# A change to a kernel

A Trainium2 kernel in raw Bass. Each change is traced through the code before it is run; then its result is given, and at the end why.

## The inputs

From the reference program:

~~~python
D_MODEL = 1024
BATCH = 1
SEQ = 4096
DEPTH = 1
DEC_BATCH = 1
DEC_SEQ = 64
PAST_LEN = 512
CHUNK = 64
GROUP_W = D_MODEL // 4
D_MIX = 4 * GROUP_W
N_SPLITS = 11
IN_COLS = N_SPLITS * GROUP_W
CONV_A_W = 3
CONV_B_W = 31
POOL_WINDOWS = (2, 4, 8, 16)
POOL_GROUPS = len(POOL_WINDOWS)
POOL_CH = GROUP_W // POOL_GROUPS
POOL_HIST = max(POOL_WINDOWS) - 1
N_MEM = 256
MEM_HEADS = 4
MEM_HEAD_DIM = GROUP_W // MEM_HEADS
EPS = 1e-6
kernel_name = 'hymba_conv_pool_memory_streaming_encoder'
_drawn_inputs = setup_inputs
def setup_inputs(seed: int = 0) -> dict:
    key = jax.random.key(seed)
    ks = jax.random.split(key, 24)
    f = jnp.float32
    nrm = lambda k, shape, scale: jax.random.normal(k, shape, f) * scale
    return {
        'x_prompt': nrm(ks[0], (BATCH, SEQ, D_MODEL), 1.0),
        'x_sample': nrm(ks[1], (DEC_BATCH, DEC_SEQ, D_MODEL), 1.0),
        'mem_prompt': nrm(ks[2], (BATCH, N_MEM, D_MODEL), 1.0),
        'state_conv_a': nrm(ks[3], (DEPTH, DEC_BATCH, CONV_A_W - 1, GROUP_W), 1.0),
        'state_conv_b': nrm(ks[4], (DEPTH, DEC_BATCH, CONV_B_W - 1, GROUP_W), 1.0),
        'state_pool': nrm(ks[5], (DEPTH, DEC_BATCH, POOL_HIST, GROUP_W), 1.0),
        'cache_mem_k': nrm(ks[6], (DEPTH, DEC_BATCH, N_MEM, MEM_HEADS, MEM_HEAD_DIM), 1.0),
        'cache_mem_v': nrm(ks[7], (DEPTH, DEC_BATCH, N_MEM, MEM_HEADS, MEM_HEAD_DIM), 1.0),
        'norm_g': 1.0 + nrm(ks[8], (DEPTH, D_MODEL), 0.05),
        'w_in': nrm(ks[9], (DEPTH, D_MODEL, IN_COLS), D_MODEL ** -0.5),
        'conv_a_w': nrm(ks[10], (DEPTH, CONV_A_W, GROUP_W), CONV_A_W ** -0.5),
        'conv_b_w': nrm(ks[11], (DEPTH, CONV_B_W, GROUP_W), CONV_B_W ** -0.5),
        'conv_b_bias': nrm(ks[12], (DEPTH, GROUP_W), 0.02),
        'ln_b_g': 1.0 + nrm(ks[13], (DEPTH, GROUP_W), 0.05),
        'ln_b_b': nrm(ks[14], (DEPTH, GROUP_W), 0.02),
        'pool_w': nrm(ks[15], (DEPTH, POOL_GROUPS, POOL_CH, POOL_CH), POOL_CH ** -0.5),
        'pool_bias': nrm(ks[16], (DEPTH, GROUP_W), 0.02),
        'pool_scale': 1.0 + nrm(ks[17], (DEPTH, GROUP_W), 0.1),
        'mem_norm_g': 1.0 + nrm(ks[18], (DEPTH, D_MODEL), 0.05),
        'w_mem_k': nrm(ks[19], (DEPTH, D_MODEL, GROUP_W), D_MODEL ** -0.5),
        'w_mem_v': nrm(ks[20], (DEPTH, D_MODEL, GROUP_W), D_MODEL ** -0.5),
        'w_out': nrm(ks[21], (DEPTH, D_MIX, D_MODEL), D_MIX ** -0.5),
        'final_norm_g': 1.0 + nrm(ks[22], (D_MODEL,), 0.05),
    }
def setup_inputs(seed=0):
    import zlib
    import numpy as np
    out = dict(_drawn_inputs(seed))
    spreads = {}
    factors = {'state_pool': 2.917,
     'conv_b_bias': 8.0,
     'ln_b_g': 5.349,
     'ln_b_b': 21.346,
     'pool_bias': 8.0,
     'state_conv_a': 2.729,
     'cache_mem_k': 3.6,
     'cache_mem_v': 2.778,
     'pool_scale': 3.488}
    for name, (base, spread) in spreads.items():
        noise = np.random.default_rng([zlib.crc32(name.encode()), seed]).standard_normal(out[name].shape)
        drawn = base * np.exp(spread * noise) if base else spread * noise
        out[name] = __import__('jax').numpy.asarray(drawn.astype(out[name].dtype))
    for name, factor in factors.items():
        out[name] = (out[name] * factor).astype(out[name].dtype)
    return out
~~~

## The kernel

This version passes the check below. Parts that the changes do not touch are left out, as marked.

~~~python
from contextlib import ExitStack
import concourse.bass as bass
from concourse import mybir
F32 = mybir.dt.float32
F32R = mybir.dt.float32r
F16 = mybir.dt.float16
BF16 = mybir.dt.bfloat16
I32 = mybir.dt.int32
ACT = mybir.ActivationFunctionType
ALU = mybir.AluOpType
AX = mybir.AxisListType
P = 128
D = 1024
KT = D // P
GW = 256
CT = GW // P
# ... lines 17 to 20 left out
CHUNKS = SEQ // N
LAST = CHUNKS - 1
TA, TB, HP = 3, 31, 15
HA, HB = TA - 1, TB - 1
HEADS, HD, NMEM = 4, 64, 256
PAIRS, MT = HEADS // 2, NMEM // P
WINDOWS = (2, 4, 8, 16)
EPS = 1e-6
HALF = 512
# ... lines 30 to 32 left out
SLOTS = ["b_a", "b_v", "x_q", "c_u", "a_c", "a_x", "a_b", "a_g", "mix", "b_g", "zf", "c_g", "x_g",
         "zb", "t0", "t1", "t2", "t3"]
# ... lines 35 to 39 left out
    FIRST += [f"w{_n + AHEAD}"] if _n + AHEAD < NG else []
FIRST += ["zb", "n0", "n1", "n2", "n3"]
NFIRST = len(FIRST)
# ... lines 43 to 49 stand in the diff
MAGIC = 0x5F3759DF
NEWTON = 3
RSQRT = 4 + 2 * NEWTON
# ... lines 53 to 56 left out
def encoder_program(nc, x_prompt, x_sample, mem_prompt, state_conv_a, state_conv_b, state_pool,
# ... lines 58 to 62 left out
    with ctx:
        def sb(name, shape, dt=F32):
            return ctx.enter_context(nc.sbuf_tensor(name, shape, dt))
        def sem(name):
# ... lines 67 to 76 stand in the diff
        y_lo = sb("y_lo", [P, KT, N], F32R)
        xb = sb("xb", [P, D])
        ob = sb("ob", [P, 2, D])
        kt_hi = sb("kt_hi", [P, PAIRS, NMEM], F32R)
        kt_lo = sb("kt_lo", [P, PAIRS, NMEM], F32R)
        v_hi = sb("v_hi", [P, MT, PAIRS, 3 * HD], F32R)
        v_lo = sb("v_lo", [P, MT, PAIRS, 3 * HD], F32R)
        probs = sb("probs", [P, 2, 2, NMEM])
        kv = probs[:, :, :, :].rearrange("p b h m -> p b (h m)")
        pt_hi = sb("pt_hi", [P, 2, MT, N], F32R)
        pt_lo = sb("pt_lo", [P, 2, MT, N], F32R)
# ... lines 88 to 93 left out
        gate = sb("gate", [P, 3, CT, N])
        dq_hi = sb("dq_hi", [P, CT, N], F32R)
        dq_lo = sb("dq_lo", [P, CT, N], F32R)
# ... lines 97 to 113 stand in the diff
        tiny = sb("tiny", [P, CT])
        w_sq = sb("w_sq", [P, FT])
        w_exp = sb("w_exp", [P, FT])
# ... lines 117 to 129 left out
        U = [ctx.enter_context(nc.psum_tensor(f"u{b}", [P, HALF], F32)) for b in range(3)]
        sps = ctx.enter_context(nc.psum_tensor("sps", [P, 2, HALF], F32))
        qps = ctx.enter_context(nc.psum_tensor("qps", [P, 2, HALF], F32))
        ops = ctx.enter_context(nc.psum_tensor("ops", [P, HALF], F32))
# ... lines 134 to 137 left out
            def at(self, i, k):
                return i * self.per + k
        def signal(name, per=1):
            return Signal(name, per)
        def needed(value):
            return type(value) is not int or value > 0
        c_in, ident_ok, consts_ok, ctr, cev, pw_in, pw_ok = (
            signal(n) for n in ("c_in", "ident_ok", "consts_ok", "ctr", "cev", "pw_in", "pw_ok"))
        ramp_s, zero_ok, gf_in = signal("ramp_s"), signal("zero_ok"), signal("gf_in")
        mt_ready = signal("mt_ready")
        first_in = [signal(f"first_in{j}") for j in range(4)]
        w_in_ok = [signal(f"w_in_ok{g}") for g in range(NG)]
        gx_in, gm_in, gsq_ok, gx_ok, tiny_ok = (signal(n) for n in ("gx_in", "gm_in", "gsq_ok", "gx_ok", "tiny_ok"))
        wsq_ok, wscl_ok, whi_ok, wlo_ok = (signal(n) for n in ("wsq_ok", "wscl_ok", "whi_ok", "wlo_ok"))
        kw_in = [signal(f"kw_in{b}") for b in range(4)]
        mn_hi, mn_lo, kw_hi, kw_lo, kvp, kv_ok, kv_in, ktp, kt_h, kt_l, v_h, v_l = (
            signal(n) for n in ("mn_hi", "mn_lo", "kw_hi", "kw_lo", "kvp", "kv_ok", "kv_in", "ktp",
                                "kt_h", "kt_l", "v_h", "v_l"))
        st_in, stp, st_ok, stored_st = (signal(n) for n in ("st_in", "stp", "st_ok", "stored_st"))
        x_in = signal("x_in", 32)
        x_sq, x_v, x_scaled = signal("x_sq", 2), signal("x_v", 2 * RSQRT), signal("x_scaled", 2)
        h_hi_ok, h_lo_ok = signal("h_hi_ok", 4), signal("h_lo_ok", 4)
        u_ready = signal("u_ready", len(SLOTS))
        s_ready, pt_ready, pv_ready, o_piece = signal("s_ready", 2), signal("pt_ready", 2), signal("pv_ready", 2), signal("o_piece", PIECES)
        hist_ok, sig_ok, glu_ok, conv_step = signal("hist_ok", 3), signal("sig_ok"), signal("glu_ok"), signal("conv_step", 2 * TB)
        bn_s, ln_v, zt_ok, zs_ok, bg_ok, yb_ok = (
            signal("bn_s", 2), signal("ln_v", RSQRT + 2 * NEWTON), signal("zt_ok"),
            signal("zs_ok"), signal("bg_ok"), signal("yb_ok"))
        ac_ok, va_ok, conv_a, ag_ok, ya_ok = signal("ac_ok"), signal("va_ok"), signal("conv_a", 4 * CT), signal("ag_ok"), signal("ya_ok")
        cu_ok, win_ok, d_ok, d_hi, d_lo, mix_ok, cg_ok, yc_ok = (
            signal("cu_ok"), signal("win_ok", 4), signal("d_ok"), signal("d_hi"), signal("d_lo"),
            signal("mix_ok"), signal("cg_ok"), signal("yc_ok"))
        q_hi, q_lo, nmax_ok, exp_ok, rcp_ok, p_ok = (
# ... lines 171 to 178 stand in the diff
            if type(i) is int and i == 0:
                n = FIRST.index(name)
                return n + 1, U[n % 3]
            k = SLOTS.index(name)
            if type(i) is int and i == CHUNKS:
                return NFIRST + len(SLOTS) * (CHUNKS - 1) - 2 + k + 1, U[(NFIRST - 2 + k) % 3]
            return (i - 1) * len(SLOTS) + NFIRST + k + 1, U[(NFIRST + k) % 3]
        EMPTIED = {"b_a": (sig_ok, 1), "b_v": (glu_ok, 1), "x_q": (q_lo, 1), "c_u": (cu_ok, 1),
                   "a_c": (ac_ok, 1), "a_x": (va_ok, 1), "a_b": (conv_a, 4 * CT), "a_g": (ag_ok, 1),
                   "mix": (mix_ok, 1), "b_g": (bg_ok, 1), "zf": (zt_ok, 1), "c_g": (cg_ok, 1),
                   "x_g": (xg_ok, 1), "zb": (zs_ok, 1)}
        EMPTIED |= {f"w{g}": (wscl_ok, 3 * g + 1) for g in range(NG)}
        def emptied(i, name):
            if type(i) is int and i == 0:
# ... lines 193 to 198 left out
            else:
                k = SLOTS.index(name)
                order = SLOTS[:-2] if type(i) is int and i == CHUNKS else SLOTS
# ... lines 202 to 213 left out
        w_out_v = w_out[0].rearrange("(k p) (h c) -> h k p c", p=P, c=HALF)
        def pos(name):
            return ORDER.index(name) * CT
# ... lines 217 to 223 stand in the diff
            return w_raw(j).rearrange("p k c -> p (k c)")
        block = ctx.enter_context(nc.Block())
        @block.sync
        def _(sp):
# ... lines 228 to 230 left out
            def load_memory_weights(k):
                if k >= 4:
                    sp.wait_ge(kw_lo.sem, k - 3)
                sp.dma_start(raw[:, k % 4, 0:GW], w_mem_k[0, k * P:(k + 1) * P, :]).then_inc(kw_in[k % 4].sem, 16)
                sp.dma_start(raw[:, k % 4, GW:2 * GW], w_mem_v[0, k * P:(k + 1) * P, :]).then_inc(kw_in[k % 4].sem, 16)
# ... lines 236 to 245 left out
            sp.dma_start(gm[:, :], mem_norm_g[0].partition_broadcast(P)).then_inc(gm_in.sem, 16)
            load_split(2)
            load_split(3)
            sp.wait_ge(u_ready.sem, FIRST.index("t1") + 1)
# ... lines 250 to 262 left out
            for k in range(4, KT):
                load_memory_weights(k)
            sp.wait_ge(kw_lo.sem, KT)
            load_split(NG - 1)
            sp.wait_ge(kv_ok.sem, 2)
            for dst, off in ((new_k, 0), (new_v, GW)):
                sp.dma_start(dst[0, 0].rearrange("(t p) h d -> p t (h d)", p=P), kv[:, :, off:off + GW]).then_inc(kv_in.sem, 16)
            def store_states(k, outs):
                sp.wait_ge(st_ok.sem, 2 * k + 2)
                (a, b, c) = outs
# ... lines 273 to 296 stand in the diff
                            sp.dma_start(kv_s[:, :, off:off + GW], src[0, 0].rearrange("(t p) h d -> p t (h d)", p=P)).then_inc(kv_in.sem, 16)
                        sp.dma_start(z[0:HB, 0, :], state_conv_b[0, 0]).then_inc(st_in.sem, 16)
                        sp.dma_start(z[0:HP, 1, :], state_pool[0, 0]).then_inc(st_in.sem, 16)
                        sp.dma_start(yc[0:HA, 1, :], state_conv_a[0, 0]).then_inc(st_in.sem, 16)
                    if q == 8 and x_next is not None:
# ... lines 302 to 307 stand in the diff
                if type(i) is int and i >= LAST:
                    store_states(i - LAST, ((new_a_p, new_b_p, new_c_p), (new_a_s, new_b_s, new_c_s))[i - LAST])
# ... lines 310 to 312 left out
            def prompt_chunk(i, here, nxt, after):
                sync_chunk(i, N, [x_prompt[0, bass.ds(h, P), :] for h in here], [y_prompt[0, bass.ds(h, P), :] for h in here],
# ... lines 315 to 320 stand in the diff
            prompt_chunk(LAST - 1, [(LAST - 1) * N, (LAST - 1) * N + P], LAST * N + P, None)
            prompt_chunk(LAST, [LAST * N, LAST * N + P], None, None)
# ... lines 323 to 328 left out
        def _(pe):
            def three(out, a_hi, a_lo, b_hi, b_lo, first, last):
                nc.tensor.matmul(out, a_hi, b_hi, start=first, stop=False)
                nc.tensor.matmul(out, a_hi, b_lo, start=False, stop=False)
                return nc.tensor.matmul(out, a_lo, b_hi, start=False, stop=last)
            def transposes(i, names, j, rows=xb):
                m = j[1]
                pe.wait_ge(x_scaled.sem, j[0] + 1)
                for h, name in enumerate(names):
# ... lines 338 to 340 left out
                    _, bank = slot(i, name)
# ... lines 342 to 344 left out
                    ins.then_inc(u_ready.sem, 1)
            def weight_sums(g):
# ... lines 347 to 349 left out
                _, bank = slot(0, f"w{g}")
                nc.tensor.matmul(bank[:, 0:CT], ones[:, :], tiny[:, :], start=True, stop=False)
                pe.wait_ge(wsq_ok.sem, CT * (g + 1))
                nc.tensor.matmul(bank[:, 0:CT], ones[:, :], w_sq[:, CT * g:CT * g + CT], start=False,
                                 stop=True).then_inc(u_ready.sem, 1)
            def project(i, n, name):
# ... lines 356 to 358 left out
                _, bank = slot(i, name)
                if name == ORDER[0]:
                    pe.wait_ge(h_lo_ok.sem, h_lo_ok.at(i, 4 if n == N else 2))
                for c in range(CT):
                    if type(i) is int and i == 0:
# ... lines 364 to 368 left out
                ins.then_inc(u_ready.sem, 1)
            def scores(i, n, p):
                nt = len(tiles(n))
                if p == 0:
                    pe.wait_ge(q_lo.sem, q_lo.at(i, 1))
                    if not (type(i) is int and i == 0):
                        pe.wait_ge(r_ok.sem, r_ok.at(i, -2))
# ... lines 376 to 385 left out
            def probs_t(i, n, p):
                nt = len(tiles(n))
                if p == 0:
                    if not (type(i) is int and i == 0):
                        pe.wait_ge(r_ok.sem, r_ok.at(i, 0))
# ... lines 391 to 399 left out
                ins.then_inc(pt_ready.sem, 1)
# ... lines 401 to 412 left out
            def mix(i, n):
# ... lines 414 to 416 left out
                _, bank = slot(i, "mix")
                pe.wait_ge(d_lo.sem, d_lo.at(i, 1))
                if type(i) is int and i == 0:
# ... lines 420 to 423 left out
                ins.then_inc(u_ready.sem, 1)
            def z_rows(i, n):
# ... lines 426 to 428 left out
                _, bank = slot(i, "zf")
                pe.wait_ge(conv_step.sem, conv_step.at(i, 2 * TB))
                for t, t0, m in tiles(n):
                    for c in range(CT):
                        ins = nc.tensor.transpose(bank[0:m, t * GW + c * P:t * GW + (c + 1) * P],
                                                  z[:, c, t0:t0 + m], ident[:, :])
                ins.then_inc(u_ready.sem, 1)
            def z_back(i, n):
                free = emptied(i, "zb")
                if free:
                    pe.wait_ge(*free)
                _, bank = slot(i, "zb")
                pe.wait_ge(zt_ok.sem, zt_ok.at(i, 1))
                for t, t0, m in tiles(n):
                    for c in range(CT):
                        ins = nc.tensor.transpose(bank[:, c * N + t0:c * N + t0 + m],
                                                  zt[0:m, t, c * P:(c + 1) * P], ident[0:m, 0:m])
                ins.then_inc(u_ready.sem, 1)
            def out_half(i, n, half, nxt=None):
                banks = sps if half == 0 else qps
                if half == 0:
                    pe.wait_ge(exp_ok.sem, exp_ok.at(i, 4 if n == N else 2))
                else:
                    pe.wait_ge(pt_lo_ok.sem, pt_lo_ok.at(i, 4))
                for a in range(KT):
# ... lines 454 to 461 stand in the diff
                    ins.then_inc(o_piece.sem, 1)
                    if half == 1 and a == 5 and type(i) is int and i == LAST:
                        keys_t(1)
                    if nxt and a == 5:
                        transposes(i, *nxt)
            def keys_t(k):
                if k == 0:
                    pe.wait_ge(kv_ok.sem, 2)
                else:
                    pe.wait_ge(kv_in.sem, 64)
                    pe.wait_ge(yx_ok.sem, yx_ok.at(LAST, 1))
                for p in range(PAIRS):
                    for t in range(MT):
                        ins = nc.tensor.transpose(ops[:, p * NMEM + t * P:p * NMEM + (t + 1) * P],
                                                  (kv, kv_s)[k][:, t, p * P:(p + 1) * P], ident[:, :])
# ... lines 477 to 484 left out
            def memory_products():
                pe.wait_ge(mn_lo.sem, 4)
                for k in range(KT):
                    pe.wait_ge(kw_lo.sem, k + 1)
                    for t in range(MT):
                        ins = three(sps[:, t, :], y_hi[:, k, t * P:(t + 1) * P], y_lo[:, k, t * P:(t + 1) * P],
                                    wo_hi[:, k % WST, :], wo_lo[:, k % WST, :], k == 0, k == KT - 1)
                    ins.then_inc(kvp.sem, 1)
            def chunk(i, n, nxt):
                first = type(i) is int and i == 0
                def prj(name):
                    project(i, n, name)
                    g = ORDER.index(name) + AHEAD
                    if first and g < NG:
                        weight_sums(g)
                project(i, n, "b_a")
                if first:
# ... lines 502 to 530 left out
                if nxt:
                    transposes(i, *nxt[0])
                out_half(i, n, 0)
                out_half(i, n, 1, nxt[1] if len(nxt) > 1 else None)
            def states_out(n):
                for src, ln, b, off in ((glu, HB, 0, 0), (cu, HP, 0, GW), (va, HA, 1, 0)):
# ... lines 537 to 550 left out
            def next_tiles(i, names=("t0", "t1", "t2", "t3")):
                return [(names[0:2], (2 * i + 4, P)), (names[2:4], (2 * i + 5, P))]
            chunk(0, N, next_tiles(0, ("n0", "n1", "n2", "n3")))
            with pe.Fori(1, LAST) as i:
                chunk(i, N, next_tiles(i))
            chunk(LAST, N, [(("t0", "t1"), (2 * LAST + 4, SAMPLE))])
            states_out(N)
            pe.wait_ge(kt_l.sem, 2)
            pe.wait_ge(st_in.sem, 48)
            for c in range(CT):
                nc.tensor.transpose(ops[:, c * P:c * P + HB], z[0:HB, 0, c * P:(c + 1) * P], ident[0:HB, 0:HB])
# ... lines 562 to 567 left out
            pe.wait_ge(r_ok.sem, r_ok.at(CHUNKS, 2))
            states_out(SAMPLE)
        @block.scalar
        def _(act):
            def at(i, name):
                n, bank = slot(i, name)
                act.wait_ge(u_ready.sem, n)
                return bank[:, :].rearrange("p (c n) -> p c n", c=CT)
# ... lines 576 to 581 left out
            def squares(j, m, i=0, rows=xb, loaded=None):
                act.wait_ge(loaded or x_in.sem, 16 if loaded else 16 * (j - 3))
                if needed(j):
                    act.wait_ge(x_v.sem, RSQRT * j)
                if needed(o_sq.at(i, 0)):
                    act.wait_ge(o_sq.sem, o_sq.at(i, 0))
                nc.scalar.activation(junk[0:m, :], rows[0:m, :], ACT.Square,
                                     accum_out=X_SQ[0:m, 0:1]).then_inc(x_sq.sem, 1)
            def rows_hi(i, names, j, t, m):
                for h, name in enumerate(names):
                    n, bank = slot(i, name)
# ... lines 593 to 603 stand in the diff
                    if j > 1:
                        act.wait_ge(wsq_ok.sem, j - 1)
                    nc.scalar.activation(junkw[:, j % 2, :], w_flat(j), ACT.Square, accum_out=w_sq[:, j:j + 1]).then_inc(wsq_ok.sem, 1)
            def w_high(g):
# ... lines 608 to 610 left out
                for j in (CT * g, CT * g + 1):
                    nc.scalar.activation(w_hi[:, j], w_raw(j), ACT.Copy, scale=w_scl[:, j:j + 1]).then_inc(whi_ok.sem, 1)
            def exps(i, n, p):
                nt = len(tiles(n))
                for t, t0, m in tiles(n):
# ... lines 616 to 618 left out
                    if s >= 2:
                        act.wait_ge(pt_ready.sem, pt_ready.at(i, (s - 2) // nt + 1))
                    elif type(i) is int and i == 0:
                        act.wait_ge(kv_in.sem, 32)
                        act.wait_ge(v_l.sem, 1)
                    else:
                        act.wait_ge(pt_ready.sem, pt_ready.at(i, 0))
                        if type(i) is int and i == CHUNKS:
# ... lines 627 to 632 left out
            def probs_hi(i, n, p):
                act.wait_ge(pt_ready.sem, pt_ready.at(i, p + 1))
                if needed(pv_ready.at(i, p)):
                    act.wait_ge(pv_ready.sem, pv_ready.at(i, p))
                for h in range(2):
                    src = qps[:, h, :].rearrange("p (k n) -> p k n", k=MT)[:, :, 0:n]
                    nc.scalar.activation(pt_hi[:, h, :, 0:n], src, ACT.Copy).then_inc(pt_hi_ok.sem, 1)
            def y_high(i, n, k, src, s):
                act.wait_ge(s.sem, s.at(i, 1))
                nc.scalar.activation(y_hi[:, k:k + CT, 0:n], src, ACT.Copy).then_inc(y_hi_ok.sem, 1)
            def keys_values_hi(k):
                act.wait_ge(ktp.sem, k + 1)
                if k == 1:
                    act.wait_ge(pv_ready.sem, pv_ready.at(LAST, 2))
                if k == 0:
                    act.wait_ge(zero_ok.sem, 3)
                nc.scalar.activation(kt_hi[:, :, :], ops[:, :].rearrange("p (a m) -> p a m", a=PAIRS), ACT.Copy,
                                     scale=HD ** -0.5).then_inc(kt_h.sem, 1)
                for t in range(MT):
                    src = (kv, kv_s)[k][:, t, GW:2 * GW].rearrange("p (a h d) -> p a h d", a=PAIRS, h=2)
                    dst = v_hi[:, t].rearrange("p a (s d) -> p a s d", s=3)[:, :, 0::2, :]
                    ins = nc.scalar.activation(dst, src, ACT.Copy)
                ins.then_inc(v_h.sem, 1)
            def states_ok(k):
                act.wait_ge(stp.sem, 2 * k + 1)
                nc.scalar.activation(ya[0:HB, 0, :], sps[0:HB, 0, 0:GW], ACT.Copy)
                nc.scalar.activation(ya[0:HP, 1, :], sps[0:HP, 0, GW:2 * GW], ACT.Copy).then_inc(st_ok.sem, 1)
                nc.scalar.activation(yc[0:HA, 0, :], sps[0:HA, 1, 0:GW], ACT.Copy).then_inc(st_ok.sem, 1)
            def memory_hi(t):
                for h in range(2):
                    src = mem_t[2 * t + h].rearrange("p (k c) -> p k c", k=4)
                    act.wait_ge(mt_ready.sem, 2 * t + h + 1)
                    nc.scalar.activation(y_hi[:, 4 * h:4 * h + 4, t * P:(t + 1) * P], src, ACT.Copy).then_inc(mn_hi.sem, 1)
            def kw(k):
                b = k % 4
                act.wait_ge(kw_in[b].sem, 32 * (k // 4 + 1))
                if needed(k - WST + 1):
                    act.wait_ge(kvp.sem, k - WST + 1)
                nc.scalar.activation(wo_hi[:, k % WST, :], raw[:, b, :], ACT.Copy).then_inc(kw_hi.sem, 1)
            def chunk(i, n, nxt):
                first = type(i) is int and i == 0
# ... lines 674 to 690 left out
                if nxt:
                    squares(nxt[0][1], nxt[0][3], i)
                scaled_out(i, n, "x_q", dq_hi[:, :, 0:n], ACT.Copy, q_hi)
                prepare(2)
                if first:
                    for k in range(4, KT):
                        kw(k)
                    act.wait_ge(pw_in.sem, 64)
                    nc.scalar.activation(pw_hi[:, :, :], ya[:, 0, :].rearrange("p (c m) -> p c m", c=CT), ACT.Copy).then_inc(pw_ok.sem, 1)
                    act.wait_ge(kvp.sem, KT)
                    nc.scalar.activation(kv[:, :, :], sps[:, :, :], ACT.Copy).then_inc(kv_ok.sem, 2)
                act.wait_ge(hist_ok.sem, hist_ok.at(i, 3))
                if needed(d_ok.at(i, 0)):
                    act.wait_ge(d_ok.sem, d_ok.at(i, 0))
                scaled_out(i, n, "c_u", cu[:, :, HP:HP + n], ACT.Copy, cu_ok)
                prepare(3)
                if first:
                    keys_values_hi(0)
                exps(i, n, 0)
                scaled_out(i, n, "a_c", gate[:, 1, :, 0:n], ACT.Copy, ac_ok)
# ... lines 711 to 714 left out
                act.wait_ge(d_ok.sem, d_ok.at(i, 1))
                act.wait_ge(s_ready.sem, s_ready.at(i, 2))
                nc.scalar.activation(dq_hi[:, :, 0:n], yc[:, :, 0:n], ACT.Copy).then_inc(d_hi.sem, 1)
# ... lines 718 to 728 left out
                act.wait_ge(glu_ok.sem, glu_ok.at(i, 1))
                scaled_out(i, n, "b_g", gate[:, 0, :, 0:n], ACT.Silu, bg_ok)
# ... lines 731 to 738 stand in the diff
                u = at(i, "zb")
                for c in range(CT):
                    ins = nc.scalar.activation(z[:, c, 0:n], u[:, c, 0:n], ACT.Silu,
                                               scale=cst[:, c, R_LNG:R_LNG + 1], bias=cst[:, c, R_LNB:R_LNB + 1])
                ins.then_inc(zs_ok.sem, 1)
# ... lines 744 to 757 stand in the diff
                    act.wait_ge(o_v.sem, o_v.at(i, 0))
                for t, _, m in tiles(n):
                    if needed(o_sq.at(i, t)):
                        act.wait_ge(o_sq.sem, o_sq.at(i, t))
                    if nxt:
                        act.wait_ge(x_sq.sem, nxt[-1][1] + 1)
                    nc.scalar.activation(junk[0:m, :], ob[0:m, t, :], ACT.Square,
                                         accum_out=O_SQ[0:m, t:t + 1]).then_inc(o_sq.sem, 1)
                if type(i) is int and i >= LAST:
                    states_ok(i - LAST)
            squares(0, P, rows=ob[:, 0], loaded=first_in[0].sem)
            act.wait_ge(gx_in.sem, 16)
            nc.scalar.activation(junkw[:, 0, :], gx[:, :], ACT.Square, accum_out=G_SQ).then_inc(gsq_ok.sem, 1)
            squares(1, P, rows=ob[:, 1], loaded=first_in[1].sem)
            act.wait_ge(gsq_ok.sem, 1)
            w_squares(0)
            rows_hi(0, ("t0", "t1"), 0, 0, P)
            w_squares(1)
            rows_hi(0, ("t2", "t3"), 1, 1, P)
            w_high(0)
            act.wait_ge(ctr.sem, 1)
            nc.scalar.activation(cst[:, :, :], ops[:, 0:CT * NR].rearrange("p (c r) -> p c r", c=CT), ACT.Copy).then_inc(cev.sem, 1)
            squares(2, P, loaded=first_in[2].sem)
            w_squares(2)
            squares(3, P, rows=ob[:, 0], loaded=first_in[3].sem)
# ... lines 783 to 787 left out
            with act.Fori(1, LAST) as i:
                chunk(i, N, next_tiles(i))
            chunk(LAST, N, [(("t0", "t1"), 2 * LAST + 4, 0, SAMPLE)])
            chunk(CHUNKS, SAMPLE, [])
        @block.vector
        def _(dve):
            def at(i, name):
                n, bank = slot(i, name)
                dve.wait_ge(u_ready.sem, n)
                return bank[:, :].rearrange("p (c n) -> p c n", c=CT)
            def rsqrt(s, i, k, sq, v, w, y, mul, add=EPS):
                if needed(s.at(i, k)):
# ... lines 800 to 815 left out
            def rows_rms(j, m):
                dve.wait_ge(x_sq.sem, j + 1)
                if needed(j):
                    dve.wait_ge(x_scaled.sem, j)
                rsqrt(x_v, 0, RSQRT * j, X_SQ[0:m, 0:1], X_V[0:m, 0:1], X_SH[0:m, 0:1], X_Y[0:m, 0:1], 1.0 / D)
            def rows_scale(j, m, gain=gx, rows=xb):
                dve.wait_ge(x_v.sem, RSQRT * (j + 1))
                nc.vector.scalar_tensor_tensor(rows[0:m, :], rows[0:m, :], X_Y[0:m, 0:1], gain[0:m, :],
                                               ALU.mult, ALU.mult).then_inc(x_scaled.sem, 1)
            def rows_lo(i, names, hi_base, t, m):
                for h, name in enumerate(names):
                    n, bank = slot(i, name)
                    dve.wait_ge(h_hi_ok.sem, hi_base + h + 1)
# ... lines 829 to 838 stand in the diff
                                        ALU.bitwise_and).then_inc(gx_ok.sem, 1)
                dve.wait_ge(gx_ok.sem, 1)
# ... lines 841 to 845 left out
            def w_scale(g):
                n, bank = slot(0, f"w{g}")
                o = slice(CT * g, CT * g + CT)
                dve.wait_ge(u_ready.sem, n)
# ... lines 850 to 856 left out
            def w_low(g):
                dve.wait_ge(wscl_ok.sem, 3 * g + 3)
                for j in (CT * g, CT * g + 1):
# ... lines 860 to 862 left out
                    nc.vector.scalar_tensor_tensor(w_lo[:, j].rearrange("p k c -> p (k c)"), w_flat(j), w_scl[:, j:j + 1],
                                                   w_hi[:, j].rearrange("p k c -> p (k c)"),
                                                   ALU.mult, ALU.subtract).then_inc(wlo_ok.sem, 1)
# ... lines 866 to 897 left out
            def probs_lo(i, n, p):
                for h in range(2):
                    dve.wait_ge(pt_hi_ok.sem, pt_hi_ok.at(i, 2 * p + h + 1))
                    src = qps[:, h, :].rearrange("p (k n) -> p k n", k=MT)[:, :, 0:n]
                    nc.vector.tensor_tensor(pt_lo[:, h, :, 0:n], src, pt_hi[:, h, :, 0:n].bitcast(F32), ALU.subtract).then_inc(pt_lo_ok.sem, 1)
            def memory_lo(t):
                for h in range(2):
# ... lines 905 to 907 left out
                    nc.vector.tensor_tensor(y_lo[o], src, y_hi[o].bitcast(F32), ALU.subtract).then_inc(mn_lo.sem, 1)
            def kw(k):
                b = k % 4
                dve.wait_ge(kw_hi.sem, k + 1)
                nc.vector.tensor_tensor(wo_lo[:, k % WST, :], raw[:, b, :],
                                        wo_hi[:, k % WST, :].bitcast(F32), ALU.subtract).then_inc(kw_lo.sem, 1)
            def chunk(i, n, nxt):
                first = type(i) is int and i == 0
# ... lines 916 to 957 left out
                if first:
# ... lines 959 to 962 left out
                    nc.vector.tensor_tensor(pw_lo[:, :, :], ya[:, 0, :].rearrange("p (c m) -> p c m", c=CT),
                                            pw_hi[:, :, :].bitcast(F32), ALU.subtract).then_inc(pw_ok.sem, 1)
# ... lines 965 to 987 left out
                ins.then_inc(d_ok.sem, 1)
# ... lines 989 to 1003 left out
                nc.vector.tensor_tensor(dq_lo[:, :, 0:n], yc[:, :, 0:n], dq_hi[:, :, 0:n].bitcast(F32), ALU.subtract).then_inc(d_lo.sem, 1)
# ... lines 1005 to 1032 left out
                if needed(zt_ok.at(i, 0)):
                    dve.wait_ge(zt_ok.sem, zt_ok.at(i, 0))
                n_zf, bank = slot(i, "zf")
                dve.wait_ge(u_ready.sem, n_zf)
                for t, _, m in tiles(n):
                    ins = nc.vector.bn_stats(bn6[0:m, t, :], bank[0:m, t * GW:(t + 1) * GW])
# ... lines 1039 to 1048 left out
                rsqrt(ln_v, i, 0, mv[0:m0, 0:nt, 1], L_V[0:m0, 0:nt], L_SH[0:m0, 0:nt], L_Y[0:m0, 0:nt], 1.0)
                dve.wait_ge(ln_v.sem, ln_v.at(i, 4 + 2 * NEWTON * nt))
                for t, _, m in tiles(n):
# ... lines 1052 to 1059 stand in the diff
                                        gate[:, 2, :, 0:n], ALU.mult).then_inc(yx_ok.sem, 1)
                dve.wait_ge(zs_ok.sem, zs_ok.at(i, 1))
                dve.wait_ge(bg_ok.sem, bg_ok.at(i, 1))
# ... lines 1063 to 1080 stand in the diff
                dve.wait_ge(o_sq.sem, o_sq.at(i, nt))
                if needed(o_ok.at(i, 0)):
                    dve.wait_ge(o_ok.sem, o_ok.at(i, 0))
                rsqrt(o_v, i, 0, O_SQ[0:m0, 0:nt], O_V[0:m0, 0:nt], O_SH[0:m0, 0:nt], O_Y[0:m0, 0:nt], 1.0 / D)
# ... lines 1085 to 1090 left out
            def add_half(i, n, half):
                banks = sps if half == 0 else qps
                dve.wait_ge(o_piece.sem, o_piece.at(i, (half + 1) * KT))
                for t, _, m in tiles(n):
                    if half == 0:
                        dve.wait_ge(res_in[t].sem, res_in[t].at(i, 16))
                    c = slice(half * HALF, (half + 1) * HALF)
                    nc.vector.tensor_tensor(ob[0:m, t, c], banks[0:m, t, :], ob[0:m, t, c], ALU.add).then_inc(r_ok.sem, 1)
            def keys_values_lo(k):
                dve.wait_ge(kt_h.sem, k + 1)
                nc.vector.scalar_tensor_tensor(kt_lo[:, :, :], ops[:, :].rearrange("p (a m) -> p a m", a=PAIRS),
                                               HD ** -0.5, kt_hi[:, :, :].bitcast(F32), ALU.mult, ALU.subtract).then_inc(kt_l.sem, 1)
                dve.wait_ge(v_h.sem, k + 1)
                for t in range(MT):
                    src = (kv, kv_s)[k][:, t, GW:2 * GW].rearrange("p (a h d) -> p a h d", a=PAIRS, h=2)
                    hi = v_hi[:, t].rearrange("p a (s d) -> p a s d", s=3)[:, :, 0::2, :]
                    lo = v_lo[:, t].rearrange("p a (s d) -> p a s d", s=3)[:, :, 0::2, :]
                    ins = nc.vector.tensor_tensor(lo, src, hi.bitcast(F32), ALU.subtract)
                ins.then_inc(v_l.sem, 1)
# ... lines 1110 to 1124 left out
            rows_rms(0, P)
            gain_scale()
            rows_scale(0, P, gx, ob[:, 0])
            rows_rms(1, P)
            rows_scale(1, P, gx, ob[:, 1])
            rows_lo(0, ("t0", "t1"), 0, 0, P)
            w_scale(0)
            rows_lo(0, ("t2", "t3"), 2, 1, P)
# ... lines 1133 to 1136 left out
            rows_rms(2, P)
            dve.wait_ge(gm_in.sem, 16)
            rows_scale(2, P, gm)
            w_low(1)
            rows_rms(3, P)
            rows_scale(3, P, gm, ob[:, 0])
# ... lines 1143 to 1146 left out
            with dve.Fori(1, LAST) as i:
                chunk(i, N, next_tiles(i))
            chunk(LAST, N, [(2 * LAST + 4, 4 * LAST + 4, SAMPLE, 0, ("t0", "t1"))])
# ... lines 1150 to 1160 left out
        def _(pool):
            def y_low(i, n, k, src, a):
                pool.wait_ge(y_hi_ok.sem, y_hi_ok.at(i, a + 1))
                nc.gpsimd.tensor_tensor(y_lo[:, k:k + CT, 0:n], src, y_hi[:, k:k + CT, 0:n].bitcast(F32),
                                        ALU.subtract).then_inc(y_lo_ok.sem, 1)
# ... lines 1166 to 1173 stand in the diff
                pool.wait_ge(win_ok.sem, win_ok.at(i, 2))
                nc.gpsimd.tensor_tensor(sa[:, 1, 6:S2 + n], sb_[:, 1, 4:S4 + n], sb_[:, 1, 0:S4 + n - 4], ALU.add).then_inc(win_ok.sem, 1)
                pool.wait_ge(win_ok.sem, win_ok.at(i, 3))
                r = slice(HD, P)
                last = nc.gpsimd.tensor_tensor(sb_[r, 1, S4:S4 + n], sa[r, 1, S2:S2 + n], sa[r, 1, S2 - 8:S2 + n - 8], ALU.add)
                if first:
                    last.then_inc(ramp_s.sem, 1)
                    pool.wait_ge(ramp_s.sem, 5)
                    nc.gpsimd.tensor_tensor(sa[0:HD, :, S2:S2 + 16], sa[0:HD, :, S2:S2 + 16], ramp[0:HD], ALU.mult)
# ... lines 1183 to 1203 left out
            with pool.Fori(1, LAST) as i:
                chunk(i, N)
            chunk(LAST, N)
# ... lines 1207 to 1210 left out
_OUTS = [(1, SEQ, D), (1, SAMPLE, D), (1, 1, HA, GW), (1, 1, HB, GW), (1, 1, HP, GW),
         (1, 1, NMEM, HEADS, HD), (1, 1, NMEM, HEADS, HD), (1, 1, HA, GW), (1, 1, HB, GW), (1, 1, HP, GW)]
# ... lines 1213 to 1227 left out
~~~

## The check

Each version is built for the chip and then run in the instruction-level simulator with its race detector on. The run must end, and the outputs must be finite and agree with the reference within bounds. A version can fail by a data race, a semaphore race, a deadlock, NaN or inf, wrong values, a read of memory that it has not written, or a refusal by the build. The simulator fills memory that was never written with NaN and refuses most reads of bytes that still belong to an earlier tile. The race detector takes semaphore waits and drains, with what follows from them, as order. Queue order serves between TensorE's matmuls and transposes, except in the row-tile case below; on another engine it does not order a compute instruction's write after an earlier compute instruction's read, whatever the distance. It also counts as data races, when nothing orders them, two engines on one PSUM bank and 32-partition quadrant, reads included; two matmuls from different row tiles of one tiling mode into one bank and quadrant; and two Pool instructions in which different Q7 cores both read or both write the same 16 partitions, the cores being counted from each operand's start partition. A wait on an engine's compute instruction covers its earlier compute instructions. Most reads of SBUF or PSUM bytes last written under another tensor's name are refused, padding included.

## Change 1, to the kernel above

~~~diff
--- before.py
+++ after.py
@@ -43,7 +43,7 @@
 Y_ORDER = [0, 4, 6, 2]
 K_ORDER = [k + c for k in Y_ORDER for c in range(CT)]
 PIECES = 2 * KT
-RAW, WST = 8, 4
+RAW, WST, RING = 4, 4, 8
 R_AW, R_BW = 0, TA
 R_BIAS, R_LNG, R_LNB, R_PB, R_PS = range(TA + TB, TA + TB + 5)
 NR = TA + TB + 5
@@ -67,10 +67,11 @@
             return ctx.enter_context(nc.semaphore(name))
         w_hl = sb("w_hl", [P, 2, FT, KT, P], F16)
         w_hi, w_lo = w_hl[:, 0], w_hl[:, 1]
-        stage = sb("stage", [P, 2, KT, P])
-        raw = stage[:, :, :, :].rearrange("p a b c -> p (a b c)").rearrange("p (s n) -> p s n", n=HALF)
-        wo_hi = sb("wo_hi", [P, WST, HALF], F32R)
-        wo_lo = sb("wo_lo", [P, WST, HALF], F32R)
+        with nc.sbuf_tensor("stage", [P, 4 * HALF], F32) as stage, nc.sbuf_tensor("gm", [P, D], F32) as gm,                 nc.sbuf_tensor("junkw", [P, 2, D], BF16) as junkw:
+            raw = stage[:, :].rearrange("p (s n) -> p s n", n=HALF)
+        ring = sb("ring", [P, RING, 2, HALF], F32R)
+        wo_hi, wo_lo = ring[:, :, 0], ring[:, :, 1]
+        wo_split = nc.dram_tensor("wo_split", (PIECES, P, 2, HALF), F32).ap()
         h_hi = sb("h_hi", [P, KT, N], F16)
         h_lo = sb("h_lo", [P, KT, N], F16)
         y_hi = sb("y_hi", [P, KT, N], F32R)
@@ -97,17 +98,15 @@
         S2, S4 = HP - 1, HP - 3
         sa = sb("sa", [P, CT, S2 + N])
         sb_ = sb("sb4", [P, CT, S4 + N])
-        zt = sa[:, :, :].rearrange("p a b -> p (a b)")[:, 0:2 * GW].rearrange("p (t c) -> p t c", t=2)
+        zt = sb("zt", [P, 2, GW])
         junk = sb("junk", [P, D], BF16)
-        raws = [raw[:, b, :] for b in range(4)] + [kv[:, b, :] for b in range(MT)] + [
+        raws = [kv[:, b, :] for b in range(MT)] + [
             win[:, :, :].rearrange("p a b -> p (a b)")[:, 0:HALF] for win in (sb_, sa)]
         kv_s = gate[:, 0:MT, :, :].rearrange("p b c n -> p b (c n)")
         pw_hi = sb("pw_hi", [P, CT, P], F32R)
         pw_lo = sb("pw_lo", [P, CT, P], F32R)
         gf = sb("gf", [P, D])
         gx = sb("gx", [P, D])
-        gm = sb("gm", [P, D])
-        junkw = sb("junkw", [P, 2, D], BF16)
         iramp = sb("iramp", [P, CT, 16], I32)
         ident = sb("ident", [P, P])
         ones = sb("ones", [P, P])
@@ -171,8 +170,9 @@
             signal("q_hi"), signal("q_lo"), signal("nmax_ok", 2), signal("exp_ok", 4), signal("rcp_ok", 4), signal("p_ok", 4))
         pt_hi_ok, pt_lo_ok, xg_ok, yx_ok = signal("pt_hi_ok", 4), signal("pt_lo_ok", 4), signal("xg_ok"), signal("yx_ok")
         y_hi_ok, y_lo_ok = signal("y_hi_ok", 4), signal("y_lo_ok", 4)
-        raw_in = [signal(f"raw_in{b}", 16 * PIECES // RAW) for b in range(RAW)]
-        wo_hi_ok, wo_lo_ok = signal("wo_hi_ok", PIECES), signal("wo_lo_ok", PIECES)
+        raw_in = [signal(f"raw_in{b}") for b in range(RAW)]
+        wo_hi_ok, wo_lo_ok, wo_kept = signal("wo_hi_ok"), signal("wo_lo_ok"), signal("wo_kept")
+        wo_in = [signal(f"wo_in{b}", 16 * PIECES // RING) for b in range(RING)]
         res_in, stored = [signal(f"res_in{t}", 16) for t in range(2)], [signal(f"stored{t}", 16) for t in range(2)]
         r_ok, o_sq, o_v, o_ok = signal("r_ok", 4), signal("o_sq", 2), signal("o_v", RSQRT + 2 * NEWTON), signal("o_ok")
         def slot(i, name):
@@ -217,7 +217,7 @@
         def w_raw(j):
             g = j // CT + 1
             if g == NG:
-                return stage[:, j % 2]
+                return stage[:, (j % 2) * D:(j % 2 + 1) * D].rearrange("p (k c) -> p k c", c=P)
             return (w_hi, w_lo)[j % 2][:, CT * g:CT * g + CT].rearrange("p a k c -> p (a k c)").bitcast(F32).rearrange(
                 "p (k c) -> p k c", c=P)
         def w_flat(j):
@@ -273,24 +273,29 @@
                 sp.dma_start(b[0, 0], ya[0:HB, 0, :]).then_inc(stored_st.sem, 16)
                 sp.dma_start(c[0, 0], ya[0:HP, 1, :]).then_inc(stored_st.sem, 16)
                 sp.dma_start(a[0, 0], yc[0:HA, 0, :]).then_inc(stored_st.sem, 16)
+            def keep(q):
+                sp.wait_ge(wo_lo_ok.sem, q + 1)
+                sp.dma_start(wo_split[q], ring[:, q % RING].bitcast(F32)).then_inc(wo_kept.sem, 16)
             def sync_chunk(i, n, x_here, y_here, x_next, x_after):
-                if type(i) is int and i == 0:
+                first = type(i) is int and i == 0
+                if first:
                     sp.wait_ge(wlo_ok.sem, FT)
                 for t, _, m in tiles(n):
-                    if not (type(i) is int and i == 0):
+                    if not first:
                         sp.wait_ge(stored[t].sem, stored[t].at(i, 0))
                     sp.dma_start(ob[0:m, t, :], x_here[t]).then_inc(res_in[t].sem, 16)
+                if first:
+                    sp.wait_ge(pt_ready.sem, 2)
+                    sp.wait_ge(d_ok.sem, 1)
                 for q in range(PIECES):
-                    if q == 4:
-                        sp.wait_ge(pt_ready.sem, pt_ready.at(i, 2))
-                    elif q == 6:
-                        sp.wait_ge(d_ok.sem, d_ok.at(i, 1))
-                    elif q == 7:
-                        sp.wait_ge(u_ready.sem, slot(i, "zb")[0])
-                    elif q >= RAW or q < 4 and not (type(i) is int and i == 0):
-                        sp.wait_ge(wo_lo_ok.sem, wo_lo_ok.at(i, q - RAW + 1))
                     half, k = q // KT, K_ORDER[q % KT]
-                    sp.dma_start(raws[q % RAW], w_out_v[half, k]).then_inc(raw_in[q % RAW].sem, 16)
+                    if first:
+                        if q >= RAW:
+                            keep(q - RAW)
+                        sp.dma_start(raws[q % RAW], w_out_v[half, k]).then_inc(raw_in[q % RAW].sem, 16)
+                    else:
+                        sp.wait_ge(o_piece.sem, o_piece.at(i, q - RING + 1))
+                        sp.dma_start(ring[:, q % RING].bitcast(F32), wo_split[q]).then_inc(wo_in[q % RING].sem, 16)
                     if type(i) is int and i == LAST and q == KT:
                         sp.wait_ge(y_lo_ok.sem, y_lo_ok.at(LAST, 4))
                         for src, off in ((cache_mem_k, 0), (cache_mem_v, GW)):
@@ -302,6 +307,9 @@
                         v = NFIRST - 2 if type(i) is int and i == 0 else i * len(SLOTS) + NFIRST - 2
                         sp.wait_ge(u_ready.sem, v)
                         sp.dma_start(xb[:, :], x_next).then_inc(x_in.sem, 16)
+                if first:
+                    for q in range(PIECES - RAW, PIECES):
+                        keep(q)
                 if x_after is not None:
                     sp.wait_ge(u_ready.sem, i * len(SLOTS) + NFIRST)
                     sp.dma_start(xb[0:x_after.shape[0], :], x_after).then_inc(x_in.sem, 16)
@@ -315,6 +323,7 @@
                            x_prompt[0, bass.ds(nxt, P), :] if nxt is not None else None,
                            x_prompt[0, bass.ds(after, P), :] if after is not None else x_sample[0] if nxt is not None else None)
             prompt_chunk(0, [0, P], N + P, 2 * N)
+            sp.wait_ge(wo_kept.sem, 16 * PIECES)
             with sp.Fori(1, LAST - 1) as i:
                 h0, h1, nx, af = (sp.snap(i * N + t) for t in (0, P, N + P, 2 * N))
                 prompt_chunk(i, [h0, h1], nx, af)
@@ -454,8 +463,11 @@
                     q = half * KT + a
                     if half == 0 and a % CT == 0:
                         pe.wait_ge(y_lo_ok.sem, y_lo_ok.at(i, a // CT + 1))
-                    pe.wait_ge(wo_lo_ok.sem, wo_lo_ok.at(i, q + 1))
-                    k, s = K_ORDER[a], q % WST
+                    k, s = K_ORDER[a], q % RING
+                    if type(i) is int and i == 0:
+                        pe.wait_ge(wo_lo_ok.sem, q + 1)
+                    else:
+                        pe.wait_ge(wo_in[s].sem, wo_in[s].at(i - 1, 16 * (q // RING + 1)))
                     for t, t0, m in tiles(n):
                         ins = three(banks[0:m, t, :], y_hi[:, k, t0:t0 + m], y_lo[:, k, t0:t0 + m],
                                     wo_hi[:, s, :], wo_lo[:, s, :], a == 0, a == KT - 1)
@@ -593,11 +605,12 @@
                     act.wait_ge(u_ready.sem, n)
                     src = bank[:, :].rearrange("p (k c) -> p k c", k=4)[:, :, 0:m]
                     nc.scalar.activation(h_hi[:, 4 * h:4 * h + 4, t * P:t * P + m], src, ACT.Copy).then_inc(h_hi_ok.sem, 1)
-            def piece_hi(i, q):
-                act.wait_ge(raw_in[q % RAW].sem, raw_in[q % RAW].at(i, 16 * (q // RAW + 1)))
-                if needed(o_piece.at(i, q - WST + 1)):
-                    act.wait_ge(o_piece.sem, o_piece.at(i, q - WST + 1))
-                nc.scalar.activation(wo_hi[:, q % WST, :], raws[q % RAW], ACT.Copy).then_inc(wo_hi_ok.sem, 1)
+            def piece_hi(q):
+                act.wait_ge(raw_in[q % RAW].sem, 16 * (q // RAW + 1))
+                if q >= RING:
+                    act.wait_ge(o_piece.sem, q - RING + 1)
+                    act.wait_ge(wo_kept.sem, 16 * (q - RING + 1))
+                nc.scalar.activation(wo_hi[:, q % RING, :], raws[q % RAW], ACT.Copy).then_inc(wo_hi_ok.sem, 1)
             def w_squares(g):
                 act.wait_ge(w_in_ok[g].sem, 16 * CT)
                 for j in (CT * g, CT * g + 1):
@@ -731,8 +744,9 @@
                 y_high(i, n, 0, ya[:, :, 0:n], ya_ok)
                 act.wait_ge(va_ok.sem, va_ok.at(i, 1))
                 scaled_out(i, n, "c_g", gate[:, 1, :, 0:n], ACT.Silu, cg_ok)
-                for q in range(WST):
-                    piece_hi(i, q)
+                if first:
+                    for q in range(RAW):
+                        piece_hi(q)
                 scaled_out(i, n, "x_g", gate[:, 2, :, 0:n], ACT.Silu, xg_ok)
                 y_high(i, n, 4, yc[:, :, 0:n], yc_ok)
                 y_high(i, n, 6, gate[:, 2, :, 0:n], yx_ok)
@@ -744,14 +758,18 @@
                 if nxt:
                     rows_hi(i, nxt[0][0], *nxt[0][1:])
                 y_high(i, n, 2, z[:, :, 0:n], yb_ok)
-                for q in range(WST, PIECES):
-                    piece_hi(i, q)
-                    if q == KT + 1 and len(nxt) > 1:
-                        squares(nxt[1][1], nxt[1][3], i)
-                    if type(i) is int and i == LAST and q == PIECES - 1:
-                        keys_values_hi(1)
-                    if q == KT + 7 and len(nxt) > 1:
-                        rows_hi(i, nxt[1][0], *nxt[1][1:])
+                if first:
+                    for q in range(RAW, KT + 2):
+                        piece_hi(q)
+                if len(nxt) > 1:
+                    squares(nxt[1][1], nxt[1][3], i)
+                if first:
+                    for q in range(KT + 2, PIECES):
+                        piece_hi(q)
+                if type(i) is int and i == LAST:
+                    keys_values_hi(1)
+                if len(nxt) > 1:
+                    rows_hi(i, nxt[1][0], *nxt[1][1:])
                 nt = len(tiles(n))
                 act.wait_ge(r_ok.sem, r_ok.at(i, 2 * nt))
                 if needed(o_v.at(i, 0)):
@@ -829,10 +847,10 @@
                     src = bank[:, :].rearrange("p (k c) -> p k c", k=4)[:, :, 0:m]
                     o = (slice(None), slice(4 * h, 4 * h + 4), slice(t * P, t * P + m))
                     nc.vector.tensor_tensor(h_lo[o], src, h_hi[o], ALU.subtract).then_inc(h_lo_ok.sem, 1)
-            def piece_lo(i, q):
-                dve.wait_ge(wo_hi_ok.sem, wo_hi_ok.at(i, q + 1))
-                nc.vector.tensor_tensor(wo_lo[:, q % WST, :], raws[q % RAW],
-                                        wo_hi[:, q % WST, :].bitcast(F32), ALU.subtract).then_inc(wo_lo_ok.sem, 1)
+            def piece_lo(q):
+                dve.wait_ge(wo_hi_ok.sem, q + 1)
+                nc.vector.tensor_tensor(wo_lo[:, q % RING, :], raws[q % RAW],
+                                        wo_hi[:, q % RING, :].bitcast(F32), ALU.subtract).then_inc(wo_lo_ok.sem, 1)
             def gain_scale():
                 dve.wait_ge(gsq_ok.sem, 1)
                 nc.vector.tensor_scalar(G_EXP.bitcast(I32), G_SQ.bitcast(I32), 1, EXP_MASK, ALU.logical_shift_right,
@@ -1052,8 +1070,9 @@
                     ins = nc.vector.tensor_scalar(zt[0:m, t, :], bank[0:m, t * GW:(t + 1) * GW], mv[0:m, t, 0:1],
                                                   L_Y[0:m, t:t + 1], ALU.subtract, ALU.mult)
                 ins.then_inc(zt_ok.sem, 1)
-                for q in range(WST):
-                    piece_lo(i, q)
+                if first:
+                    for q in range(RAW):
+                        piece_lo(q)
                 dve.wait_ge(xg_ok.sem, xg_ok.at(i, 1))
                 dve.wait_ge(pv_ready.sem, pv_ready.at(i, 2))
                 nc.vector.tensor_tensor(gate[:, 2, :, 0:n], ops[:, :].rearrange("p (c n) -> p c n", c=CT)[:, :, 0:n],
@@ -1063,18 +1082,23 @@
                 nc.vector.tensor_tensor(z[:, :, 0:n], z[:, :, 0:n], gate[:, 0, :, 0:n], ALU.mult).then_inc(yb_ok.sem, 1)
                 if nxt:
                     rows_lo(i, nxt[0][4], nxt[0][1], 0, nxt[0][2])
-                for q in range(WST, PIECES):
-                    piece_lo(i, q)
-                    if q == KT + 2 and len(nxt) > 1:
-                        rows_rms(nxt[1][0], nxt[1][2])
-                    if q == KT + 5 and len(nxt) > 1:
-                        rows_scale(nxt[1][0], nxt[1][2])
-                    if q == KT + 3:
-                        add_half(i, n, 0)
-                    if type(i) is int and i == LAST and q == PIECES - 1:
-                        keys_values_lo(1)
-                    if q == KT + 7 and len(nxt) > 1:
-                        rows_lo(i, nxt[1][4], nxt[1][1], 1, nxt[1][2])
+                if first:
+                    for q in range(RAW, KT + 3):
+                        piece_lo(q)
+                if len(nxt) > 1:
+                    rows_rms(nxt[1][0], nxt[1][2])
+                    rows_scale(nxt[1][0], nxt[1][2])
+                if first:
+                    for q in range(KT + 3, KT + 5):
+                        piece_lo(q)
+                add_half(i, n, 0)
+                if first:
+                    for q in range(KT + 5, PIECES):
+                        piece_lo(q)
+                if type(i) is int and i == LAST:
+                    keys_values_lo(1)
+                if len(nxt) > 1:
+                    rows_lo(i, nxt[1][4], nxt[1][1], 1, nxt[1][2])
                 add_half(i, n, 1)
             def normalise(i, n):
                 nt, m0 = len(tiles(n)), min(n, P)
@@ -1166,8 +1190,6 @@
             def chunk(i, n):
                 first = type(i) is int and i == 0
                 pool.wait_ge(cu_ok.sem, cu_ok.at(i, 1))
-                if needed(zs_ok.at(i, 0)):
-                    pool.wait_ge(zs_ok.sem, zs_ok.at(i, 0))
                 nc.gpsimd.tensor_tensor(sa[:, :, 0:S2 + n], cu[:, :, 1:HP + n], cu[:, :, 0:HP + n - 1], ALU.add).then_inc(win_ok.sem, 1)
                 pool.wait_ge(win_ok.sem, win_ok.at(i, 1))
                 nc.gpsimd.tensor_tensor(sb_[:, :, 0:S4 + n], sa[:, :, 2:S2 + n], sa[:, :, 0:S2 + n - 2], ALU.add).then_inc(win_ok.sem, 1)
~~~

### Trace

1. Hunks in order.
- Constants: `RAW, WST, RING = 4, 4, 8`.
- Allocation: `stage`, `gm` and `junkw` sit in a `with` that closes. Then `ring` [P, 8, 2, 512] F32R is allocated, `wo_hi`/`wo_lo` become views of it, and DRAM `wo_split` is new.
- `zt` leaves `sa` for its own 2 KiB, and `raws` is now two `kv` slices, `sb_` and `sa`.
- Signals: `raw_in`, `wo_hi_ok` and `wo_lo_ok` count chunk 0 only. `wo_kept` and `wo_in[8]` are new.
- `w_raw` indexes the flat `stage`.
- Sync: `keep(q)` stores a split piece. Chunk 0 loads raw pieces and later chunks reload `wo_split`. After chunk 0 SP waits for all stores.
- PE: `out_half` takes slot `q % RING` and waits on `wo_lo_ok` or `wo_in`.
- ACT and DVE: `piece_hi`/`piece_lo` run only in chunk 0, and the squares, rows and half additions move out of the loops.
- Pool: the `zs_ok` wait is removed.

2. Sizes. `ring` is 8*2*512*4 = 32768 bytes per partition, 4096 per slot. The scoped three are 8192 + 4096 + 4096 = 16384, half of `ring`. Old `wo_hi` plus `wo_lo` were 16384, so the growth is about 2 KiB for `zt`. The rest of the total is left out.

3. Does `w_raw(j)` still name the same bytes? The old `stage[:, j % 2]` was 1024 floats as (8, 128). The new slice (j % 2)*1024 onward, rearranged with c=128, is the same. Same values.

4. Pieces against the scoped tensors in chunk 0. SP passes `wlo_ok` FT before any raw load, and `piece_hi(0)` waits `raw_in[0]` 16. The DVE reads of `stage` in `w_low` and of `gm` in `rows_scale` precede that increment, and the DVE's `piece_lo` follows `wo_hi_ok`. The pieces are therefore ordered behind those readers, on whichever slots they fall.

5. Memory weights against the scoped tensors. `kw(k)` is unchanged: it reads `raw[:, b, :]` and writes `wo_hi[:, k % WST, :]`, ring slots 0 to 3. If `ring` starts at `stage`'s base, slot 0 hi is bytes 0..2047, exactly raw 0, and slot 0 lo is bytes 2048..4095, exactly raw 1. The ACT's `kw(0)` would then rewrite raw 0 under the name `ring` before the DVE reads it as `stage`, and the DVE's lo write would hit raw 1 while `kw(1)` may read it. If reuse runs from the high end, the overlap is slots 4 to 7 and `kw` is clear. The placement is not in the printed code, so this is a serious hazard that stays conditional.

6. Are the raw buffers free at the first load? `raws[0]` and `raws[1]` are `kv` over `probs`. SP waits `pt_ready` 2, after both pairs are transposed. `raws[2]` and `raws[3]` are `sb_` and `sa`, and SP waits `d_ok` 1 after the windows are consumed. `zt` no longer lives in `sa`, so the `zb` wait has nothing left to protect.

7. Pool's removed wait. The chunk 1 write of `sa` must follow the chunk 0 piece reads on both engines. Pool waits `cu_ok.at(1,1)`. Before that increment the ACT passed `r_ok` at 2*nt = 4, which the DVE reaches in `add_half(0, n, 1)`, after `piece_lo(15)`, which itself waited `wo_hi_ok` 16. In later chunks the ACT's wait on `d_ok.at(i, 0)` before `c_u` covers the window readers. The same `r_ok` path orders the rewriting of `probs`.

8. `zt` across chunks. The DVE writes it after `u_ready` for `zf` of chunk i, a PE instruction issued after the `z_back` of chunk i-1 that read `zt`. No race there.

9. Progress in chunk 0. At q=4 SP does `keep(0)` (`wo_lo_ok` 1), then loads raw 0 again. At q=8 it needs `wo_lo_ok` 5, then loads x. The ACT issues `piece_hi` 4..9 and then squares for j=5, needing `x_in` 32. `piece_hi(8)` needs `o_piece` 1, and `out_half` at a=0 needs only `wo_lo_ok` 1, `y_lo_ok` 1 and `exp_ok` 4. The DVE's `piece_lo(10)` follows `piece_hi(10)`, placed after squares. PE's a=5 of half 1 (q=13) waits `x_scaled`, and piece 13 needs `o_piece` 6, already past. No cycle appears.

10. Steady ring. For chunk 1, q=0, SP waits `o_piece` 16-7 = 9: piece 8 used slot 0, so it is free. q=15 waits 24, freeing piece 7 of the same chunk. PE waits `wo_in[s]` at (i-1)*32 + 16 or 32: chunk 1 gives 16 for q<8 and 32 after. Each slot has its own semaphore, and its next load follows an `o_piece` that needed the previous load. At most one load per semaphore is in flight. The last store is behind `wo_kept` 256 = 16*16, a full total that is unambiguous.

11. Is `wo_kept` as clean at its intermediate values? `keep(q)` is `sp.wait_ge(wo_lo_ok.sem, q + 1)` and then a DMA with `.then_inc(wo_kept.sem, 16)`. Nothing makes `keep(1)` wait for `keep(0)` to complete. `piece_hi(8)` waits `act.wait_ge(wo_kept.sem, 16 * (q - RING + 1))`, that is 16, and before that `raw_in[0]` at 48. The third load on `raw_in[0]` (q=8) is issued after `keep(4)`, so by this wait SP has issued `keep(0)` to `keep(4)`, all on one semaphore.

12. Can 16 come from something other than `keep(0)`? The Trainium skill's DMA page, "Why a DMA increments its semaphore by 16 and not by 1", says the engines finish independently and that two DMAs in flight on one semaphore can satisfy a threshold before the earlier has landed. It also says completion is not FIFO per issuing engine. Taken alone, `keep(1)` or `keep(4)` could thus supply increments toward 16. The ACT would then overwrite slot 0 hi while `keep(0)` may still read it.

13. Does `o_piece` 1 or `raw_in[0]` close this? `o_piece` covers PE's read, and `raw_in[0]` covers a different DMA. Neither orders the store. The same question arises at q=9 with 32 and on to q=15 with 128.

14. Elsewhere, printed partial waits avoid this: `kw_in`, `raw_in` and `wo_in` are per slot, `res_in` and `stored` per tile, and the x load after `x_next` is gated by `u_ready`.

15. Ranking. The `kw` overlap, if the placement makes it, would surface earlier as a refused read or data race, but it rests on unseen placement. The `wo_kept` doubt rests on printed lines wherever `ring` lands. The forecast is a semaphore race at `piece_hi(8)`'s wait on `wo_kept`, with a write-after-read race on ring slot 0 as its companion.

Verdict before the run: it fails with a semaphore race (chance of passing: 6 in 100).

### Result

The version failed with a data race.

~~~text
RaceCondition: Single-core race (core 0)
READ(stage) without proper synchronization with prior op WRITE(ring) which is Activation instruction #34, but this READ is only synchronized with Activation instructions through #22.
Prior Instruction I-3745 : ACT Activation wait:S[kw_in1]>=32 out=[dt.float32r@ring_set+1024:[[8192, 128], [1, 512]]] in=[dt.float32@stage_set+512:[[2048, 128], [1, 512]], 0, 1, 0] func=ActivationFunctionType.Copy  update:S[kw_hi]++1
Current Instruction I-3747 : ACT Activation wait:S[kw_in2]>=32 out=[dt.float32r@ring_set+2048:[[8192, 128], [1, 512]]] in=[dt.float32@stage_set+1024:[[2048, 128], [1, 512]], 0, 1, 0] func=ActivationFunctionType.Copy  update:S[kw_hi]++1
~~~

## Trying a fix

Step 5's conditional overlap is real: `kw(1)` writes at `ring` +1024, slot 1 hi, over `stage` +1024, raw 2, before `kw(2)` reads it. Slots 4 to 7 lie past the scoped 16384 bytes. Steps 11 to 13's `wo_kept` doubt also remains, so each store must await its predecessor.

~~~diff
--- before.py
+++ after.py
@@ -276,4 +276,6 @@
             def keep(q):
                 sp.wait_ge(wo_lo_ok.sem, q + 1)
+                if q:
+                    sp.wait_ge(wo_kept.sem, 16 * q)
                 sp.dma_start(wo_split[q], ring[:, q % RING].bitcast(F32)).then_inc(wo_kept.sem, 16)
             def sync_chunk(i, n, x_here, y_here, x_next, x_after):
@@ -501,5 +503,5 @@
                     for t in range(MT):
                         ins = three(sps[:, t, :], y_hi[:, k, t * P:(t + 1) * P], y_lo[:, k, t * P:(t + 1) * P],
-                                    wo_hi[:, k % WST, :], wo_lo[:, k % WST, :], k == 0, k == KT - 1)
+                                    wo_hi[:, WST + k % WST, :], wo_lo[:, WST + k % WST, :], k == 0, k == KT - 1)
                     ins.then_inc(kvp.sem, 1)
             def chunk(i, n, nxt):
@@ -682,5 +684,5 @@
                 if needed(k - WST + 1):
                     act.wait_ge(kvp.sem, k - WST + 1)
-                nc.scalar.activation(wo_hi[:, k % WST, :], raw[:, b, :], ACT.Copy).then_inc(kw_hi.sem, 1)
+                nc.scalar.activation(wo_hi[:, WST + k % WST, :], raw[:, b, :], ACT.Copy).then_inc(kw_hi.sem, 1)
             def chunk(i, n, nxt):
                 first = type(i) is int and i == 0
@@ -928,6 +930,6 @@
                 b = k % 4
                 dve.wait_ge(kw_hi.sem, k + 1)
-                nc.vector.tensor_tensor(wo_lo[:, k % WST, :], raw[:, b, :],
-                                        wo_hi[:, k % WST, :].bitcast(F32), ALU.subtract).then_inc(kw_lo.sem, 1)
+                nc.vector.tensor_tensor(wo_lo[:, WST + k % WST, :], raw[:, b, :],
+                                        wo_hi[:, WST + k % WST, :].bitcast(F32), ALU.subtract).then_inc(kw_lo.sem, 1)
             def chunk(i, n, nxt):
                 first = type(i) is int and i == 0
~~~

Memory weights now use ring slots 4 to 7 on all three engines, clear of `stage`, `gm` and `junkw`; pieces 4 to 7 rewrite them only after the ACT's wait on `kvp` 8. Each `keep(q)` waits for 16*q, so one store is in flight and every partial count is unambiguous. The added wait depends only on earlier stores, so it closes no cycle. The main risk is a hidden race in the regrouped chunk 0 or in unseen readers of the scoped bytes. Chance of passing: 77 in 100.

The patched version failed with a data race.

~~~text
PsumBankConflict: PSUM bank conflict (core 0): PE WRITE(sps) and the earlier DVE READ(sps) both use PSUM bank 3, partitions 0-31, and nothing orders them: the earlier instruction is DVE instruction #2915 and engine PE is only synchronized with DVE instructions through #2912. Two engines may not access one 2048-byte PSUM bank within the same 32-partition quadrant at the same time, reads included and whether or not their bytes overlap (here partitions 0-127 on DVE and 0-29 on PE): the bank is one single-ported RAM per partition and the hardware does not arbitrate. On trn2 the NEFF runs to completion and NRT reports TRAINIUM_NC_ERROR_TYPE_PSUM_COLLISION (NRT_EXEC_COMPLETED_WITH_ERR, code 1004), a colliding read can return corrupted data and a colliding Activation or DVE write is mostly dropped; measured for every pairing of a PE write, an Activation read or write and a DVE read or write in one block, clean across quadrants and across banks. Order the two with a semaphore wait, or put them on different banks. (neuron-cc's scheduler fences such pairs, in a pass concourse does not run; Til
~~~

### A second try, on top of the first

The first fault is gone; the run now reaches one that it hid. The PE write covers `sps` bank 3, partitions 0-29: 30 rows are `HB`, so it is likely `states_out(N)` after `chunk(LAST)`. The DVE read, #2915, is `add_half(LAST, N, 0)`; the PE knows the DVE only through #2912. The message is cut at its end. Before the change, `add_half` came after `piece_lo` of q = KT + 3, and the PE's `wo_lo_ok` waits for later pieces covered it. The change replaced those waits outside chunk 0 by `wo_in`, which says nothing of the DVE's half 0 addition. The PE needs `r_ok.at(LAST, 2)`, raised by both half 0 additions. The sample's `states_out` already waits `r_ok.at(CHUNKS, 2)`, and a following chunk's `scores` and `probs_t` have `r_ok` waits of their own.

~~~diff
--- before.py
+++ after.py
@@ -569,4 +569,5 @@
                 chunk(i, N, next_tiles(i))
             chunk(LAST, N, [(("t0", "t1"), (2 * LAST + 4, SAMPLE))])
+            pe.wait_ge(r_ok.sem, r_ok.at(LAST, 2))
             states_out(N)
             pe.wait_ge(kt_l.sem, 2)
~~~

The count is reached when both tiles of half 0 are added, so both `sps` banks are free before the state transposes. The additions need `o_piece` 8 of the same chunk, already issued by the PE, and nothing that comes after the new wait, so no cycle appears. Later `r_ok` increments follow on the same DVE queue. The chunks before LAST have run without a report; the remaining risk is another order that the steady `wo_lo_ok` waits used to supply in the tail. Chance of passing: 80 in 100.

The patched version passed the check.

The pass confirms both moves: `kw` on slots 4 to 7, and the half 0 additions ahead of the PE's next write to `sps`. Both races are cured with the ring kept; the patched version was not run on a chip. The wait in `keep` gives up overlap between stores. Its need is unproven; one semaphore per slot would order less. That the PE write belongs to `states_out(N)`, and that DVE instruction #2915 is the half 0 addition, was inferred: the message names neither function, and part of `states_out` is left out. The pass with a wait placed between the two agrees with it. The first try's words that each store "must await its predecessor" are stricter than the rule.

## Why change 1 failed

The check decides the first race: waits and drains give order, and none that covers the ACT's write to `ring` in `kw(1)` stands between it and the ACT's later read of `stage` in `kw(2)`. The queue order of the ACT does not serve here. Here order alone would not save the data, since the write destroys a piece that is still unread. Before the change `stage`, `wo_hi` and `wo_lo` were separate live tensors. A chip would compute wrong memory keys and values, by the code's own arithmetic.

The second race falls under the check's bank rule: two engines on one PSUM bank and 32-partition quadrant must be ordered, reads included.

The trace in hindsight. Step 5 had the overlap and then left it: "The placement is not in the printed code, so this is a serious hazard that stays conditional." The closed `with` directly followed by the allocation of `ring` pointed to reuse from the freed base. The step also followed only the writes of `kw(0)`, not those of `kw(1)` against the next read. No step asked what order the removed `wo_lo_ok` waits had given besides the ring, so the trace missed the second race.

Steps 12, 13 and 15 ranked `wo_kept` first, and the verdict named the wrong kind of race. The first run stopped at an earlier fault and both later runs had the added wait in `keep`, so the runs neither confirm that forecast nor clear it. Step 13's "Neither orders the store" goes too far. The load of q=8, whose completion `raw_in[0]` at 48 needs, is issued after `keep(0)` on the same SP queue. Within one queue of one DMA engine a later write comes after an earlier read, and both transfers span 128 partitions, which the Trainium skill's DMA page spreads over all 16 engines. On that count `keep(0)` has finished reading slot 0 before `piece_hi(8)` writes it, so the companion write-after-read race of step 15 does not follow.

To carry over. When a scoped tensor is freed just before a larger one is allocated, lay both out from the same base and run every early write to the new tensor against later reads of the old, slot by slot. Weigh a definite overwrite of live data above a doubtful semaphore threshold. When a wait is removed, list all that it ordered, not only the buffer it was named for.
